# A change to a kernel

A Trainium2 kernel in Tile for eight cores. Each change is traced through the code before it is run; then its result is given, and at the end why.

## The inputs

From the reference program:

~~~python
D_MODEL = 2048
BATCH = 1
SEQ = 256
DEPTH = 1
DIFF_HEADS = 8
DIFF_HEAD_DIM = 64
DIFF_V_DIM = 2 * DIFF_HEAD_DIM
DIFF_WIDTH = DIFF_HEADS * DIFF_V_DIM
SWA_Q_HEADS = 16
SWA_KV_HEADS = 4
SWA_GROUP = SWA_Q_HEADS // SWA_KV_HEADS
SWA_HEAD_DIM = 64
SWA_WIDTH = SWA_Q_HEADS * SWA_HEAD_DIM
SWA_KV_WIDTH = SWA_KV_HEADS * SWA_HEAD_DIM
WINDOW = 128
Q_BLOCK = 128
D_FF = 5504
NORM_EPS = 1e-6
N_BRANCHES = 2
NEG_INF = -1e30
COL_SIZES = (DIFF_WIDTH, DIFF_WIDTH, DIFF_WIDTH, SWA_WIDTH, SWA_KV_WIDTH, SWA_KV_WIDTH, N_BRANCHES * D_MODEL)
IN_COLS = DIFF_WIDTH * 3 + SWA_WIDTH + 2 * SWA_KV_WIDTH + N_BRANCHES * D_MODEL
kernel_name = "hybrid_diffattn_swa_sink_gated_macaron"
_drawn_inputs = setup_float32
def setup_float32(seed: int = 0) -> dict:
    key = jax.random.key(0)
    ks = jax.random.split(key, 20)
    f32 = jnp.float32
    def w(k, shape, fan_in):
        return jax.random.normal(k, shape, f32) * (fan_in ** -0.5)
    def gain(k, dim):
        return 1.0 + 0.02 * jax.random.normal(k, (DEPTH, dim), f32)
    return {
        "x": jax.random.normal(ks[0], (BATCH, SEQ, D_MODEL), f32),
        "ffn1_norm_pre": gain(ks[1], D_MODEL),
        "ffn1_w_in": w(ks[2], (DEPTH, D_MODEL, 2 * D_FF), D_MODEL),
        "ffn1_w_out": w(ks[3], (DEPTH, D_FF, D_MODEL), D_FF),
        "ffn1_norm_post": gain(ks[4], D_MODEL),
        "mix_norm_pre": gain(ks[5], D_MODEL),
        "w_in": w(ks[6], (DEPTH, D_MODEL, IN_COLS), D_MODEL),
        "diff_lambda": 0.1 * jax.random.normal(ks[7], (DEPTH, 4, DIFF_HEAD_DIM), f32),
        "diff_subln": gain(ks[8], DIFF_V_DIM),
        "swa_sinks": 0.5 * jax.random.normal(ks[9], (DEPTH, SWA_Q_HEADS), f32),
        "w_branch_diff": w(ks[10], (DEPTH, DIFF_WIDTH, D_MODEL), DIFF_WIDTH),
        "w_branch_swa": w(ks[11], (DEPTH, SWA_WIDTH, D_MODEL), SWA_WIDTH),
        "w_out": w(ks[12], (DEPTH, D_MODEL, D_MODEL), D_MODEL),
        "mix_norm_post": gain(ks[13], D_MODEL),
        "ffn2_norm_pre": gain(ks[14], D_MODEL),
        "ffn2_w_in": w(ks[15], (DEPTH, D_MODEL, 2 * D_FF), D_MODEL),
        "ffn2_w_out": w(ks[16], (DEPTH, D_FF, D_MODEL), D_FF),
        "ffn2_norm_post": gain(ks[17], D_MODEL),
    }
def setup_float32(seed=0):
    import zlib
    import numpy as np
    out = dict(_drawn_inputs(seed))
    spreads = {}
    factors = {'ffn1_norm_pre': 3.036,
     'ffn1_norm_post': 4.606,
     'diff_subln': 11.218,
     'swa_sinks': 17.708,
     'mix_norm_post': 10.917,
     'ffn2_norm_pre': 18.579,
     'ffn2_norm_post': 117.278}
    for name, (base, spread) in spreads.items():
        noise = np.random.default_rng([zlib.crc32(name.encode()), seed]).standard_normal(out[name].shape)
        drawn = base * np.exp(spread * noise) if base else spread * noise
        out[name] = __import__('jax').numpy.asarray(drawn.astype(out[name].dtype))
    for name, factor in factors.items():
        out[name] = (out[name] * factor).astype(out[name].dtype)
    return out
def setup_inputs():
    return {k: jnp.asarray(v).astype(jnp.bfloat16) for k, v in setup_float32(0).items()}
~~~

## The kernel

This version passes the check below.

~~~python
import math
import numpy as np
import concourse.bass as bass
from concourse import mybir
BF = mybir.dt.bfloat16
F32 = mybir.dt.float32
ACT = mybir.ActivationFunctionType
OP = mybir.AluOpType
AX = mybir.AxisListType
ET = mybir.EngineType
P = 128
NKT = 16
def pos(k):
    return (k % 2) * 8 + k // 2
DFF = 688
NJ = 6
EPS = 1e-6
ALL8 = ("core_a", "core_b", "hbm")
def input_shard_spec():
    return {
        "ffn1_w_out": (None, ALL8, None),
        "ffn2_w_out": (None, ALL8, None),
        "w_branch_diff": (None, None, ALL8),
        "w_branch_swa": (None, None, ALL8),
        "w_out": (None, ALL8, None),
        "swa_sinks": (None, ALL8),
    }
def _dist_table():
    import ml_dtypes
    i = np.arange(P)[:, None]
    j = np.arange(P)[None, :]
    prev, diag = P + i - j, i - j
    far = 1e30
    own = np.where(diag >= 0, diag, far)
    return np.concatenate([prev, own, np.where(prev < 128, prev, far), own], 1).astype(ml_dtypes.bfloat16)
def _slopes():
    out = np.zeros((8, 4), np.float32)
    for r in range(8):
        out[r, 0] = -(2.0 ** (-8.0 * (r + 1) / 8))
        for h in range(2):
            out[r, 1 + h] = -np.float32(2.0 ** (-8.0 * (2 * r + h + 1) / 16))
    return out
def _consts_bf():
    import ml_dtypes
    c = np.zeros((P, 400), np.float32)
    c[:, 0:128] = np.eye(P)
    c[:, 128:256] = 1.0
    for p in range(P):
        c[p, 256 + p % 16] = 1.0
    e = np.zeros((P, 8, P), np.float32)
    for c_ in range(8):
        for p in range(P):
            e[p, c_, c_ * 16 + p % 16] = 1.0
    return np.concatenate([c[:, :272], e.reshape(P, 1024)], 1).astype(ml_dtypes.bfloat16)
def _own_sel():
    import ml_dtypes
    c = np.zeros((8, P, 16), np.float32)
    for r in range(8):
        for t in range(16):
            c[r, 16 * r + t, t] = 1.0
    return c.reshape(8 * P, 16).astype(ml_dtypes.bfloat16)
def kernel(tc, ins, outs):
    nc = tc.nc
    pid = nc.partition_id()
    out = outs[0]
    dist_d = nc.inline_tensor(_dist_table(), name="dist_tab")
    slope_d = nc.inline_tensor(_slopes(), name="slope_tab")
    cbf_d = nc.inline_tensor(_consts_bf(), name="const_bf")
    own_d = nc.inline_tensor(_own_sel(), name="own_sel")
    G8 = [list(range(8))]
    x = ins["x"]
    with (
        tc.sbuf_pool(name="per", bufs=1) as per,
        tc.sbuf_pool(name="wk", bufs=2) as wk,
        tc.psum_pool(name="ps", bufs=1) as ps,
        tc.manual_schedule(engines={ET.PE, ET.Activation, ET.DVE, ET.SP, ET.Pool}),
    ):
        def pa(dtype=F32):
            return ps.tile([P, 512 if dtype == F32 else 1024], dtype, tag="a", bufs=6, name="pa")
        def po(dtype=F32):
            return ps.tile([P, 512 if dtype == F32 else 1024], dtype, tag="o", bufs=2, name="po")
        loads = []
        def ld(out, in_, depth=None):
            d = nc.sync.dma_start(out=out, in_=in_)
            if depth is not None and len(loads) >= depth:
                tc.add_manual_dep(d.ins, loads[-depth].ins.name,
                                  mybir.DependencyInfo(mybir.DependencyClass.Sync, mybir.DependencyReason.DATA),
                                  reason="bounded load queue")
            loads.append(d)
        cbf = per.tile([P, 1296], BF, name="cbf")
        graw = per.tile([80, 128], BF, name="graw")
        xr = [per.tile([P, 2048], BF, name=f"xr{h}") for h in range(2)]
        W1 = [per.tile([P, 2, DFF], BF, name=f"w1_{k}") for k in range(NKT)]
        WR = per.tile([P, NKT, 2, 64], BF, name="wr")
        W2 = [per.tile([P, 2048], BF, name=f"w2_{j}") for j in range(NJ)]
        bias = per.tile([P, 3, 256], F32, name="bias")
        own = per.tile([P, 16], BF, name="own")
        dist = per.tile([P, 2, 256], BF, name="dist")
        slopes = per.tile([P, 4], F32, name="slopes")
        subln = per.tile([P, 128], BF, name="subln")
        lamr = per.tile([P, 256], BF, name="lamr")
        snk = per.tile([P, 2], BF, name="snk")
        WM = [per.tile([P, 4, 1152], BF, name=f"wm{g}") for g in range(4)]
        WO = per.tile([P, 2, 2048], BF, name="wo")
        gains = per.tile([P, 96], F32, name="gains")
        gperm = per.tile([P, 96], F32, name="gperm")
        gpp = per.tile([P, 2, 16], F32, name="gpp")
        gfin = per.tile([P, 256], BF, name="gfin")
        XT = [per.tile([P, NKT, P], BF, name=f"xt{h}") for h in range(2)]
        RB = [per.tile([P, P], F32, name=f"rb{h}") for h in range(2)]
        RR0 = [per.tile([P, 1], F32, name=f"rr{h}") for h in range(2)]
        XRES = [per.tile([P, NKT, 16], F32, name=f"xres{h}") for h in range(2)]
        identf = per.tile([P, P], F32, name="identf")
        onesf = per.tile([P, P], F32, name="onesf")
        modf = per.tile([P, P], F32, name="modf")
        cst = per.tile([P, 4], F32, name="cst")
        KT = per.tile([P, 2, 2, P], BF, name="kt_all")
        QZ = [per.tile([P, 4, P], BF, name=f"qz{h}") for h in range(2)]
        VV = per.tile([P, 2, 192], BF, name="vv")
        GT = [per.tile([P, 4, P], F32, name=f"gt{h}") for h in range(2)]
        RCV = [per.tile([P, 2048], BF, name=f"rcv{h}") for h in range(2)]
        HB = [per.tile([P, 2048], BF, name=f"hb{h}") for h in range(2)]
        OBT = [per.tile([P, 2048], BF, name=f"ob{h}") for h in range(2)]
        RBX = [[per.tile([P, P], F32, name=f"rbx{s}{h}") for h in range(2)] for s in range(2)]
        OB = [t[:].rearrange("p (r f) -> p r f", r=8) for t in OBT]
        FB = HB
        YP = xr
        WB = [XT[i][:].rearrange("p k t -> p (k t)").rearrange("p (r c) -> p r c", r=8) for i in range(2)]
        ident, ones, sel = cbf[:, 0:128], cbf[:, 128:256], cbf[:, 256:272]
        selc = cbf[:, 272:1296].rearrange("p (c m) -> p c m", c=8)
        wz = WO[:, 0, 0:512]
        nc.vector.memset(wz, 0.0)
        def warm(n):
            o = po()
            for _ in range(n):
                nc.tensor.matmul(o[:], wz[:, 0:P], wz, start=True, stop=True)
        def warm2():
            o = po()
            for _ in range(2):
                nc.tensor.matmul(o[:, 0:256], ident, cbf[:, 0:256], start=True, stop=True)
        nc.scalar.dma_start(out=graw[0:16, :], in_=ins["ffn1_norm_pre"][0, :].rearrange("(k d) -> k d", k=16))
        ld(cbf[:, 0:272], cbf_d[:, 0:272])
        for q in range(2):
            ld(xr[0][:, q * 1024:(q + 1) * 1024], x[0, 0:128, q * 1024:(q + 1) * 1024])
        for i, n in enumerate(["ffn1_norm_post", "mix_norm_pre", "mix_norm_post", "ffn2_norm_pre"]):
            nc.scalar.dma_start(out=graw[16 * i + 16:16 * i + 32, :], in_=ins[n][0, :].rearrange("(k d) -> k d", k=16))
        nc.scalar.preload_act_table_set("natural_log_exp_and_others")
        HT = [per.tile([P, NJ, P], BF, name=f"ht{h}") for h in range(2)]
        nc.gpsimd.memset(WR[:, :, :, 48:64], 0.0)
        nc.gpsimd.memset(W2[5][:, :], 0.0)
        for h in range(2):
            nc.gpsimd.memset(HT[h][:, 5, :], 0.0)
        for h in range(2):
            nc.gpsimd.memset(QZ[h][:].rearrange("p a t -> p (a t)"), 0.0)
        def load_w1(name, depth, mid=None):
            src = ins[name][0].rearrange("k (g c) -> k g c", g=2)
            for k in range(NKT):
                if depth is None:
                    ld(W1[k][:], src[k * P:(k + 1) * P, :, bass.ds(pid * DFF, DFF)])
                else:
                    for g in range(2):
                        ld(W1[k][:, g, :], src[k * P:(k + 1) * P, g, bass.ds(pid * DFF, DFF)], depth(k))
                if mid and k in mid:
                    mid[k]()
        def pack_rem(k):
            nc.gpsimd.tensor_copy(WR[:, k, :, 0:48], W1[k][:, :, 640:DFF])
        def load_w2(name, depth):
            w = 1024 if depth is None else 512
            for q in range(2048 // w):
                for j in range(NJ):
                    n = min(P, DFF - j * P)
                    cs = slice(q * w, q * w + w)
                    ld(W2[j][:n, cs], ins[name][0, j * P:j * P + n, cs], depth)
        def load_x1():
            ld(xr[1][:], x[0, 128:256, :])
            ld(own[:], own_d[bass.ds(pid * P, P), :])
        load_w1("ffn1_w_in", None, {1: load_x1})
        load_w2("ffn1_w_out", None)
        wi = ins["w_in"][0]
        half = pid // 2
        D, DG, DB = 6, 6, 5
        def load_small():
            ld(slopes[:], slope_d[bass.ds(pid, 1), :].broadcast_to([P, 4]))
            ld(dist[:].rearrange("p a b -> p (a b)"), dist_d[:, :])
        def load_qkv():
            for g in range(4):
                if g == 2:
                    load_small()
                rows = wi[g * 512:(g + 1) * 512, :].rearrange("(k p) c -> p k c", p=P)
                for k in range(4):
                    n = 4 if g < 2 else 2
                    for s in range(0, 4, n):
                        ld(WM[g][:, k, 128 * s:128 * (s + n)].rearrange("p (s c) -> p s c", s=n),
                           rows[:, k, 1024 * s:1024 * (s + n)].rearrange("p (s c) -> p s c", s=n)[:, :, bass.ds(pid * 128, 128)], 4 if g < 2 else 6)
                for s in range(2):
                    ld(WM[g][:, :, 512 + 64 * s:576 + 64 * s], rows[:, :, bass.ds(half * 64 + (4096 + 256 * s), 64)], D)
        def load_gates():
            for s in range(2):
                for g in range(4):
                    rows = wi[g * 512:(g + 1) * 512, :].rearrange("(k p) c -> p k c", p=P)
                    for k in range(0, 4, 2):
                        ld(WM[g][:, k:k + 2, 640 + 256 * s:896 + 256 * s],
                           rows[:, k:k + 2, bass.ds(pid * 256 + (4608 + 2048 * s), 256)], DG)
        def load_branch():
            for i, n in enumerate(["w_branch_diff", "w_branch_swa"]):
                for q in range(4):
                    ld(WB[i][:, 2 * q:2 * q + 2, :], ins[n][0, 256 * q:256 * q + 256, :].rearrange("(k p) c -> p k c", p=P), DB)
            for q in range(4):
                for j in range(2):
                    ld(WO[:, j, q * 512:(q + 1) * 512], ins["w_out"][0, j * P:(j + 1) * P, q * 512:(q + 1) * 512], DB)
        def load_late_small():
            ld(cbf[:, 272:1296], cbf_d[:, 272:1296], D)
            for c in range(8):
                ld(gfin[16 * c:16 * c + 16, :], ins["ffn2_norm_post"][0:1, 256 * c:256 * c + 256].broadcast_to([16, 256]), D)
        load_qkv()
        ld(lamr[:], ins["diff_lambda"].rearrange("o a d -> o (a d)").broadcast_to([P, 256]))
        ld(snk[:], ins["swa_sinks"][0:1, :].broadcast_to([P, 2]))
        ld(subln[:], ins["diff_subln"][0:1, :].broadcast_to([P, 128]))
        load_gates()
        GN = {n: i for i, n in enumerate(["pre1", "post1", "prem", "postm", "pre2"])}
        G1 = gains[:, 0:16]
        def gq(n):
            return gperm[:, 16 * GN[n]:16 * GN[n] + 16]
        for i, v in enumerate([EPS, math.log(0.5), math.log(0.8)]):
            nc.vector.memset(cst[:, i:i + 1], v)
        LB = {1.0: 0.0, 0.5: cst[:, 1:2], 0.8: cst[:, 2:3]}
        def rpow(dst, src, n, post):
            nc.scalar.activation(dst, src, ACT.Ln, bias=cst[:, 0:1], scale=1.0 / n)
            nc.scalar.activation(dst, dst, ACT.Exp, bias=LB[post], scale=-0.5)
        def sigm(dst, src):
            nc.vector.tensor_scalar(src, src, -43.0, None, OP.max)
            nc.scalar.activation(dst, src, ACT.Exp, scale=-1.0)
            nc.scalar.activation(dst, dst, ACT.Ln, bias=1.0)
            nc.scalar.activation(dst, dst, ACT.Exp, scale=-1.0)
        warm(7)
        gp = po(BF)
        nc.tensor.transpose(gp[:, 0:16], graw[0:16, :], ident[0:16, 0:16])
        nc.vector.tensor_copy(gains[:, 0:16], gp[:, 0:16])
        def gains_rest():
            gp = po(BF)
            nc.tensor.transpose(gp[:, 0:80], graw[:], ident[0:80, 0:80])
            nc.vector.tensor_copy(gains[:, 16:80], gp[:, 16:80])
            nc.vector.tensor_copy(gperm[:, 0:80].rearrange("p (n j c) -> p n j c", n=5, j=2), gains[:, 0:80].rearrange("p (n c j) -> p n j c", n=5, j=2))
            nc.vector.tensor_tensor(gpp[:, 0, :], gq("post1"), gq("prem"), OP.mult)
            nc.vector.tensor_tensor(gpp[:, 1, :], gq("postm"), gq("pre2"), OP.mult)
        def stage0_t(h):
            for q in range(2):
                tp = po(BF)
                for k in range(8):
                    kk = q * 8 + k
                    nc.tensor.transpose(tp[:, k * P:(k + 1) * P], xr[h][:, kk * P:(kk + 1) * P], ident)
                for q2 in range(2):
                    ks = slice(q * 8 + q2 * 4, q * 8 + q2 * 4 + 4)
                    nc.vector.tensor_tensor(
                        XT[h][:, ks, :], tp[:, q2 * 512:(q2 + 1) * 512].rearrange("p (k t) -> p k t", k=4),
                        G1[:, ks].unsqueeze(2).broadcast_to([P, 4, P]), OP.mult)
        def stage0_ss(h):
            ss = wk.tile([P, 1], F32, name="ss0")
            nc.scalar.activation(WO[:, h, :], xr[h][:], ACT.Square, accum_out=ss[:])
            rpow(RR0[h][:], ss[:], 2048, 1.0)
            return ss
        def stage0_s(h):
            dg = wk.tile([P, P], F32, tag="dg", bufs=1, name="dg")
            nc.vector.tensor_scalar(dg[:], identf[:], RR0[h][:], None, OP.mult)
            rp = po()
            nc.tensor.matmul(rp[:, 0:128], onesf[:], dg[:], start=True, stop=True)
            nc.scalar.copy(RB[h][:], rp[:, 0:128])
            op_ = po()
            for k in range(NKT):
                nc.tensor.matmul(op_[:, pos(k) * 16:(pos(k) + 1) * 16], xr[h][:, k * P:(k + 1) * P], own[:], start=True, stop=True)
            nc.scalar.copy(XRES[h][:].rearrange("p k t -> p (k t)"), op_[:, 0:256])
        class FfnIn:
            def __init__(self, h, xsrc):
                self.x = xsrc
                self.hT = HT[h]
                self.b = [pa() for _ in range(3)]
            def k(self, k):
                for t in range(10):
                    nc.tensor.matmul(
                        self.b[t // 4][:, (t % 4) * P:(t % 4 + 1) * P], W1[k][:, t % 2, (t // 2) * P:(t // 2 + 1) * P], self.x(k),
                        start=(k == 0 and t % 4 == 0), stop=(k == NKT - 1), skip_group_check=True)
            def rem(self):
                for k in range(NKT):
                    nc.tensor.matmul(self.b[2][:, 2 * P:3 * P], WR[:, k].rearrange("p g c -> p (g c)"), self.x(k),
                                     start=False, stop=(k == NKT - 1), skip_group_check=True)
            def silu(self, rb):
                hT = self.hT
                parts = []
                for b in range(2):
                    v = self.b[b][:].rearrange("p (j g t) -> p j g t", j=2, g=2)
                    parts.append((v[:, :, 0, :], v[:, :, 1, :], hT[:, 2 * b:2 * b + 2, :], P, 2))
                v = self.b[2][:].rearrange("p (j t) -> p j t", j=4)
                parts.append((v[:, 0:1, :], v[:, 1:2, :], hT[:, 4:5, :], P, 1))
                parts.append((v[0:48, 2:3, :], v[64:112, 2:3, :], hT[0:48, 5:6, :], 48, 1))
                def fin(i, g1, th):
                    gg, uu, hh, n, c = parts[i]
                    nc.vector.tensor_tensor(th[:n], th[:n], g1[:n], OP.mult)
                    nc.vector.tensor_tensor(hh, uu, th[:n], OP.mult)
                prev = None
                gs = wk.tile([P, 4, P], F32, tag="k2a", bufs=1, name="gs")
                ts = wk.tile([P, 4, P], F32, tag="k2b", bufs=1, name="ts")
                for i, (gg, uu, hh, n, c) in enumerate(parts):
                    if i < 2:
                        g1, th = gs[:, 2 * i:2 * i + 2, :], ts[:, 2 * i:2 * i + 2, :]
                    else:
                        g1 = wk.tile([P, c, P], F32, tag=f"g1{i}", bufs=1, name="g1")
                        th = wk.tile([P, c, P], F32, tag=f"th{i}", bufs=1, name="th")
                    nc.vector.tensor_tensor(g1[:n], gg, rb[:n, :].unsqueeze(1).broadcast_to([n, c, P]), OP.mult)
                    sigm(th[:n], g1[:n])
                    if prev:
                        fin(*prev)
                    prev = (i, g1, th)
                    yield
                fin(*prev)
                yield
        with tc.collective(replica_groups=G8, shared_outs=[t[:] for t in [*RCV, *HB, *OBT, *RBX[0], *RBX[1]]], sems=26) as cc:
            sems = list(cc.sems)
            def send(dst, src, **kw):
                s = sems.pop(0)
                inc = cc.remote_dma_broadcast_einops(dst, src, remote_sem=s, **kw)
                cc.wait_inc(s, inc, acquire=[dst])
            RRX = {}
            def project(h, lhs, rhs, nk, rr, alloc, dve=True):
                yp = YP[h]
                sc = rr if rr is not None else 1.0
                for c in range(8):
                    cs = slice(c * 256, c * 256 + 256)
                    o = alloc()
                    for j in range(nk):
                        nc.tensor.matmul(o[:, 0:256], lhs(j), rhs(j)[:, cs], start=(j == 0), stop=(j == nk - 1))
                        if j < nk - 1:
                            yield
                    if c % 2 == 0 and dve:
                        nc.vector.tensor_scalar(yp[:, cs], o[:, 0:256], sc, None, OP.mult)
                    else:
                        RRX["ev", h] = nc.scalar.mul(yp[:, cs], o[:, 0:256], sc)
                    if c in (5, 7):
                        hs = slice(0, 1536) if c == 5 else slice(1536, 2048)
                        send(RCV[h][:, hs], yp[:, hs], rearrange="R (S p) f -> S (R p) f")
                    yield
            def ffn_out(h, hT, rr):
                return project(h, lambda j: hT[:, j, :], lambda j: W2[j][:, :], NJ, rr, pa)
            def colsum(src):
                sq = wk.tile([P, 256], BF, tag="sq", name="sq")
                nc.scalar.activation(sq[:], src, ACT.Square)
                return sq
            def colsum_mm(sq):
                sp = po()
                for k in range(NKT):
                    nc.tensor.matmul(sp[:, 0:16], ones, sq[:, k * 16:(k + 1) * 16], start=(k == 0), stop=(k == NKT - 1))
                return sp
            def b16(v):
                return v.unsqueeze(1).broadcast_to([P, NKT, 16])
            def bk(v):
                return v.unsqueeze(2).broadcast_to([P, NKT, 16])
            def chain(s, h, post, pre, scale):
                rcv = RCV[h]
                xgp = wk.tile([P, NKT, 16], F32, tag="xgp", name="xgp")
                nc.gpsimd.tensor_tensor(xgp[:], XRES[h][:], bk(gq(pre)), OP.mult)
                q3 = wk.tile([P, NKT, 3, 16], BF, tag="q3", bufs=1, name="q3")
                nc.gpsimd.tensor_tensor(q3[:, :, 2, :], XRES[h][:], XRES[h][:], OP.mult)
                yield
                yt = po()
                for k in range(NKT):
                    nc.tensor.matmul(yt[:, pos(k) * 16:(pos(k) + 1) * 16], rcv[:, k * P:(k + 1) * P], sel, start=True, stop=True)
                y3 = yt[:, 0:256].rearrange("p (k t) -> p k t", k=NKT)
                sq = colsum(yt[:, 0:256])
                yield
                yg = wk.tile([P, NKT, 16], F32, tag="yg", bufs=1, name="yg")
                nc.vector.tensor_tensor(yg[:], y3, bk(gpp[:, s, :]), OP.mult)
                yx = wk.tile([P, NKT, 16], F32, tag="yx", bufs=1, name="yx")
                nc.vector.tensor_tensor(yx[:], y3, bk(gq(post)), OP.mult)
                yield
                sp = colsum_mm(sq)
                r = wk.tile([P, 16], F32, tag="r", name="r")
                rpow(r[:], sp[:, 0:16], 2048, scale)
                nc.vector.tensor_tensor(yg[:], yg[:], b16(r[:]), OP.mult)
                hn = wk.tile([P, NKT, 16], BF, tag="hn", name="hn")
                nc.vector.tensor_tensor(hn[:], yg[:], xgp[:], OP.add)
                send(HB[h][:].rearrange("p (r f) -> p r f", r=8), hn[:].rearrange("p k t -> p (k t)"), repeat="R p f -> S p R f")
                yield
                nc.scalar.activation(q3[:, :, 1, :], yx[:], ACT.Square)
                nc.vector.tensor_tensor(q3[:, :, 0, :], yx[:], XRES[h][:], OP.mult)
                yield
                s3 = po()
                for k in range(NKT):
                    nc.tensor.matmul(s3[:, 0:48], ones, q3[:, k].rearrange("p a t -> p (a t)"), start=(k == 0), stop=(k == NKT - 1))
                sm = wk.tile([P, P], F32, tag="dg", bufs=1, name="sm")
                nc.scalar.copy(sm[:, 0:48], s3[:, 0:48])
                u = wk.tile([P, 16], F32, tag="u", name="u")
                nc.gpsimd.tensor_tensor(u[:], sm[:, 16:32], r[:], OP.mult)
                nc.gpsimd.tensor_tensor(u[:], u[:], sm[:, 0:16], OP.add)
                nc.gpsimd.tensor_tensor(u[:], u[:], sm[:, 0:16], OP.add)
                nc.gpsimd.tensor_tensor(u[:], u[:], r[:], OP.mult)
                nc.gpsimd.tensor_tensor(u[:], u[:], sm[:, 32:48], OP.add)
                nc.gpsimd.tensor_scalar(u[:], u[:], 0.0, None, OP.max)
                r2 = wk.tile([P, 16], F32, tag="r2", name="r2")
                rpow(r2[:], u[:], 2048, 1.0)
                send(RBX[s][h][:].rearrange("p (r f) -> p r f", r=8), r2[:], repeat="R p f -> S p R f")
                nc.gpsimd.tensor_tensor(yx[:], yx[:], b16(r[:]), OP.mult)
                nc.gpsimd.tensor_tensor(XRES[h][:], yx[:], XRES[h][:], OP.add)
                yield
                rp = po()
                nc.tensor.matmul(rp[:, 0:1], RBX[s][h][0:1, :], onesf[0:1, 0:1], start=True, stop=True)
                rr = wk.tile([P, 2], F32, tag=f"rrx{s}", name="rr")
                nc.scalar.copy(rr[:, 0:1], rp[:, 0:1])
                nc.scalar.mul(rr[:, 1:2], rp[:, 0:1], 0.125)
                RRX[s, h] = rr
                yield
            def final_res(h):
                xt = pa()
                for j in range(2):
                    nc.tensor.transpose(xt[:, j * P:(j + 1) * P], XRES[h][:, j * 8:(j + 1) * 8, :].rearrange("p k t -> p (k t)"), identf[:])
                xf = wk.tile([P, NKT, 16], F32, tag="xgp", name="xf")
                nc.scalar.copy(xf[:].rearrange("p k t -> p (k t)"), xt[:, 0:256])
                return xf
            OUTC = ((0, 6), (6, 8))
            def final_norm(h, xf):
                rcv = RCV[h]
                yt = pa()
                for c in range(8):
                    nc.tensor.matmul(yt[:, 0:256], selc[:, c, :], rcv[:, c * 256:(c + 1) * 256], start=(c == 0), stop=(c == 7))
                jq = wk.tile([P, 256], BF, tag="sq", name="jq")
                sf = wk.tile([P, 1], F32, tag="sf", name="sf")
                RRX["sq", h] = nc.scalar.activation(jq[:], yt[:, 0:256], ACT.Square, accum_out=sf[:])
                yg = wk.tile([P, 256], F32, tag="yg", bufs=1, name="ygf")
                nc.vector.tensor_tensor(yg[:], yt[:, 0:256], gfin[:], OP.mult)
                yield
                sp = pa()
                nc.tensor.matmul(sp[:, 0:1], modf[:], sf[:], start=True, stop=True)
                r = wk.tile([P, 1], F32, tag="rf", name="rf")
                rpow(r[:], sp[:, 0:1], 2048, 0.5)
                xff = xf[:].rearrange("p k t -> p (k t)")
                xo = wk.tile([P, 256], BF, tag="xo", name="xo")
                nc.vector.scalar_tensor_tensor(xo[:], yg[:], r[:], xff, OP.mult, OP.add)
                for q in range(2):
                    c0, c1 = OUTC[q]
                    send(FB[h][:, c0 * 256:c1 * 256], xo[16 * c0:16 * c1, :], repeat="R (c t) f -> S (R t) (c f)", sizes={"c": c1 - c0})
                    if h == 1:
                        store(1, q)
                yield
            def store(h, q, after=None):
                cs = slice(OUTC[q][0] * 256, OUTC[q][1] * 256)
                d = nc.sync.dma_start(out=out[0, h * P:(h + 1) * P, cs], in_=FB[h][:, cs])
                if after is not None:
                    tc.add_manual_dep(d.ins, after.ins.name,
                                      mybir.DependencyInfo(mybir.DependencyClass.Sync, mybir.DependencyReason.DATA),
                                      reason="store behind the last exchange")
            def hsrc(h):
                return lambda k: HB[h][:].rearrange("p (r f) -> p r f", r=8)[:, :, pos(k) * 16:(pos(k) + 1) * 16]
            def wm(k):
                return WM[k // 4][:, k % 4, :]
            def mix_unit(o, col, h):
                hs = hsrc(h)
                for k in range(NKT):
                    nc.tensor.matmul(o, wm(k)[:, col:col + P], hs(k), start=(k == 0), stop=(k == NKT - 1))
                    if k == 7:
                        yield
            QV = {}
            def qkv_k(h):
                hs = hsrc(h)
                kk, qq, v = pa(), pa(), pa()
                QV[h] = kk
                cols = [(kk, 0, 128), (qq, 0, 0), (kk, P, 512), (qq, P, 384), (v, 0, 256)]
                for k in range(NKT):
                    for t, o, c in cols:
                        nc.tensor.matmul(t[:, o:o + P], wm(k)[:, c:c + P], hs(k), start=(k == 0 and o == 0), stop=(k == NKT - 1), skip_group_check=True)
                    if k < NKT - 1:
                        yield
                vt = wk.tile([P, 2, P], BF, tag="vt", name="vt")
                QV[h, 3] = vt
                for c in range(4):
                    ps_ = slice(64 * (c % 2), 64 * (c % 2) + 64)
                    nc.scalar.copy(QZ[h][ps_, c, :], qq[ps_, (c // 2) * P:(c // 2 + 1) * P])
                nc.scalar.copy(vt[:, 0, :], v[:, 0:128])
                yield
            def k_evac(h):
                kk = QV[h]
                rb = RBX[0][h]
                nc.vector.tensor_tensor(KT[:, 0, h, :], kk[:, 0:P], rb[:], OP.mult)
                nc.vector.tensor_tensor(KT[0:64, 1, h, :], kk[0:64, P:2 * P], rb[0:64, :], OP.mult)
                nc.vector.tensor_tensor(KT[64:128, 1, h, :], kk[0:64, P:2 * P], rb[0:64, :], OP.mult)
                nc.vector.tensor_copy(QV[h, 3][64:128, 1, :], kk[64:128, P:2 * P])
            def v_tr(h):
                vt = QV[h, 3]
                vp = po(BF)
                nc.tensor.transpose(vp[:, 0:P], vt[:, 0, :], ident)
                nc.tensor.transpose(vp[:, P:P + 64], vt[64:128, 1, :], ident[64:128, 64:128])
                nc.scalar.mul(VV[:, h, :], vp[:, 0:192], RRX[0, h][:, 0:1])
            GP = {}
            def gates(h):
                hs = hsrc(h)
                for q in range(2):
                    g = pa()
                    GP[h, q] = g
                    for k in range(NKT):
                        for i in range(2):
                            c = 640 + (2 * q + i) * P
                            nc.tensor.matmul(g[:, i * P:(i + 1) * P], wm(k)[:, c:c + P], hs(k), start=(k == 0 and i == 0), stop=(k == NKT - 1), skip_group_check=True)
                        if k % 4 == 3:
                            yield
            def g_mul(h, q):
                rbb = RBX[0][h][:].unsqueeze(1).broadcast_to([P, 2, P])
                gt = GT[h][:, 2 * q:2 * q + 2, :]
                nc.vector.tensor_tensor(gt, GP[h, q][:, 0:2 * P].rearrange("p (a t) -> p a t", a=2), rbb, OP.mult)
                nc.vector.tensor_scalar(gt, gt, -43.0, None, OP.max)
            def g_sig(h, order):
                f = ((ACT.Exp, dict(scale=-1.0)), (ACT.Ln, dict(bias=1.0)), (ACT.Exp, dict(scale=-1.0)))
                n = [0, 0]
                for q in order:
                    gt = GT[h][:, 2 * q:2 * q + 2, :]
                    nc.scalar.activation(gt, gt, f[n[q]][0], **f[n[q]][1])
                    n[q] += 1
                    yield
            def attention(h):
                W = P * (h + 1)
                nb = h + 1
                bs = slice(256 - W, 256)
                pp = wk.tile([P, 4, 256], BF, tag="k2a", bufs=1, name="pp")
                den = wk.tile([P, 4], F32, tag="den", name="den")
                nm = wk.tile([P, 4], F32, tag="nm", name="nm")
                for br in range(2):
                    s = pa()
                    s3 = s[:, 0:2 * W].rearrange("p (c k) -> p c k", c=2)
                    kk = KT[:, br, 0:nb, :].rearrange("p b t -> p (b t)")
                    for c in range(2):
                        nc.tensor.matmul(s3[:, c, :], QZ[h][:, 2 * br + c, :], kk, start=True, stop=True)
                    sb = wk.tile([P, 2, 256], F32, tag="sb", name="sb")
                    bb = bias[:, 0:1, bs].broadcast_to([P, 2, W]) if br == 0 else bias[:, 1:3, bs]
                    nc.vector.scalar_tensor_tensor(sb[:, :, 0:W], s3, RRX[0, h][:, 1:2], bb, OP.mult, OP.add)
                    nmb = nm[:, 2 * br:2 * br + 2]
                    nc.vector.tensor_reduce(nmb, sb[:, :, 0:W], axis=AX.X, op=OP.max, negate=True)
                    if br == 1:
                        nc.vector.tensor_tensor(nmb, nmb, nsnk[:], OP.min)
                        es = wk.tile([P, 2], F32, tag="es", name="es")
                        nc.vector.tensor_tensor(es[:], snkf[:], nm[:, 2:4], OP.add)
                    yield
                    for c in range(2):
                        i = 2 * br + c
                        nc.scalar.activation(pp[:, i, 0:W], sb[:, c, 0:W], ACT.Exp, bias=nm[:, i:i + 1], accum_out=den[:, i:i + 1])
                    if br == 1:
                        nc.scalar.activation(es[:], es[:], ACT.Exp)
                    yield
                tp = [None, None]
                aT = wk.tile([P, 8, P], BF, tag="k2b", bufs=1, name="aT")
                n = 2 * nb * P
                for br in range(2):
                    tp = pa(BF)
                    for c in range(2):
                        for b in range(nb):
                            o = (c * nb + b) * P
                            nc.tensor.transpose(tp[:, o:o + P], pp[:, 2 * br + c, b * P:(b + 1) * P], ident)
                    dst = aT[:, 2 * br * nb:2 * (br + 1) * nb, :].rearrange("p a t -> p (a t)")
                    if br == 0:
                        nc.vector.tensor_copy(dst, tp[:, 0:n])
                    else:
                        nc.scalar.copy(dst, tp[:, 0:n])
                        nc.vector.tensor_tensor(den[:, 2:4], den[:, 2:4], es[:], OP.add)
                        rec = wk.tile([P, 4], F32, tag="rec", name="rec")
                        nc.vector.reciprocal(rec[:], den[:])
                        nc.vector.tensor_tensor(rec[:, 1:2], rec[:, 1:2], nlam[:], OP.mult)
                    yield
                o = po()
                for c in range(4):
                    lo, hi, vs = ((0, 128, slice(0, 128)), (128, 256, slice(0, 128)), (256, 320, slice(128, 192)), (320, 384, slice(128, 192)))[c]
                    for b in range(nb):
                        nc.tensor.matmul(o[:, lo:hi], aT[:, c * nb + b, :], VV[:, b, vs], start=(b == 0), stop=(b == nb - 1))
                yield
                t1 = wk.tile([P, P], F32, tag="t1", bufs=1, name="t1")
                nc.scalar.mul(t1[:], o[:, 128:256], rec[:, 1:2])
                od = wk.tile([P, P], F32, tag="od", bufs=1, name="od")
                nc.vector.scalar_tensor_tensor(od[:], o[:, 0:128], rec[:, 0:1], t1[:], OP.mult, OP.add)
                jk = wk.tile([P, P], F32, tag="jk", bufs=1, name="jk")
                so = wk.tile([P, 1], F32, tag="so", name="so")
                nc.scalar.activation(jk[:], od[:], ACT.Square, accum_out=so[:])
                on = wk.tile([P, 256], BF, tag="on", name="on")
                for c in range(2):
                    nc.vector.tensor_scalar(on[:, 128 + 64 * c:192 + 64 * c], o[:, 256 + 64 * c:320 + 64 * c], rec[:, 2 + c:3 + c], None, OP.mult)
                yield
                ro = wk.tile([P, 1], F32, tag="ro", name="ro")
                rpow(ro[:], so[:], 128, 0.8)
                nc.vector.scalar_tensor_tensor(on[:, 0:128], od[:], ro[:], subln[:], OP.mult, OP.mult)
                yield
                tq = po(BF)
                for c in range(2):
                    nc.tensor.transpose(tq[:, c * P:(c + 1) * P], on[:, c * P:(c + 1) * P], ident)
                oT = wk.tile([P, 256], BF, tag="oT", name="oT")
                nc.vector.tensor_copy(oT[:], tq[:, 0:256])
                send(OB[h], oT[:], repeat="R p f -> S p R f")
                yield
            ZT = {}
            def branch(h, alloc):
                b = alloc()
                for br in range(2):
                    for m in range(2):
                        i = 2 * br + m
                        for r in range(8):
                            nc.tensor.matmul(b[:, i * P:(i + 1) * P], WB[br][:, r, m * P:(m + 1) * P],
                                             OB[h][:, r, br * P:(br + 1) * P], start=(r == 0), stop=(r == 7))
                zz = wk.tile([P, 2, 256], F32, tag="sb", name="zz")
                nc.vector.tensor_tensor(zz[:].rearrange("p a t -> p (a t)"), b[:], GT[h][:].rearrange("p a t -> p (a t)"), OP.mult)
                zT = wk.tile([P, 2, P], BF, tag="zT", name="zT")
                nc.vector.tensor_tensor(zT[:].rearrange("p a t -> p (a t)"), zz[:, 0, :], zz[:, 1, :], OP.add)
                ZT[h] = zT
            def w_out(h, alloc, dve=True):
                return project(h, lambda j: ZT[h][:, j, :], lambda j: WO[:, j, :], 2, None, alloc, dve)
            def drain(g):
                for _ in g:
                    pass
            def adv(g, n=1):
                for _ in range(n):
                    next(g)
            stage0_t(0)
            nc.vector.tensor_copy(identf[:], ident)
            nc.vector.tensor_copy(onesf[:], ones)
            stage0_ss(0)
            fa = FfnIn(0, lambda k: XT[0][:, k, :])
            fb = FfnIn(1, lambda k: XT[1][:, k, :])
            for k in range(NKT):
                pack_rem(k)
            for k in range(10):
                fa.k(k)
                if k == 1:
                    stage0_t(1)
                    stage0_ss(1)
                if k == 6:
                    stage0_s(0)
                if k == 7:
                    gains_rest()
                if k == 9:
                    stage0_s(1)
                if k >= 2:
                    fb.k(k - 2)
            for k in range(10, NKT):
                fa.k(k)
            fa.rem()
            drain(fa.silu(RB[0]))
            for k in range(8, NKT):
                fb.k(k)
            fb.rem()
            load_branch()
            load_w1("ffn2_w_in", lambda k: 4 if k < 7 else 3)
            oA = ffn_out(0, fa.hT, RR0[0][:])
            sB = fb.silu(RB[1])
            adv(sB, 2)
            adv(oA, 12)
            adv(sB, 1)
            adv(oA, 12)
            adv(sB, 2)
            adv(oA, 24)
            cA = chain(0, 0, "post1", "prem", 0.5)
            next(cA)
            lamf = per.tile([P, 2, 64], F32, name="lamf")
            lv = lamr[:].rearrange("p (a b d) -> p a b d", a=2, b=2)
            lam2 = per.tile([P, 2], F32, name="lam2")
            lame = per.tile([P, 2], F32, name="lame")
            nlam = per.tile([P, 1], F32, name="nlam")
            snkf = per.tile([P, 2], F32, name="snkf")
            nsnk = per.tile([P, 2], F32, name="nsnk")
            def make_bias():
                for i in range(3):
                    nc.gpsimd.tensor_scalar(bias[:, i, :], dist[:, min(i, 1), :], slopes[:, i:i + 1], None, OP.mult)
            def small_consts():
                nc.vector.tensor_tensor(lamf[:], lv[:, :, 0, :], lv[:, :, 1, :], OP.mult)
                nc.vector.tensor_reduce(lam2[:], lamf[:], axis=AX.X, op=OP.add)
                nc.scalar.activation(lame[:], lam2[:], ACT.Exp)
                nc.vector.scalar_tensor_tensor(nlam[:], lame[:, 1:2], -0.2, lame[:, 0:1], OP.add, OP.subtract)
                nc.vector.tensor_copy(snkf[:], snk[:])
                nc.vector.tensor_scalar(nsnk[:], snk[:], -1.0, None, OP.mult)
                nc.vector.tensor_copy(modf[:].rearrange("p (c t) -> p c t", c=8), sel.unsqueeze(1).broadcast_to([P, 8, 16]))
            def run(seq):
                for w in seq.split():
                    n, _, c = w.partition("*")
                    for _ in range(int(c or 1)):
                        st = STEP[n]
                        if callable(st):
                            st()
                        else:
                            next(st)
            oB = ffn_out(1, fb.hT, RR0[1][:])
            cB = chain(0, 1, "post1", "prem", 0.5)
            cA1 = chain(1, 0, "postm", "pre2", 1.0)
            cB1 = chain(1, 1, "postm", "pre2", 1.0)
            def tail_loads():
                load_w2("ffn2_w_out", DB)
                load_late_small()
            F = {}
            def fstep(h):
                if h not in F:
                    F[h] = [FfnIn(h, hsrc(h)), 0]
                f = F[h]
                f[0].k(f[1])
                if h == 0 and f[1] < 10:
                    pack_rem(f[1])
                f[1] += 1
            def pack_rest():
                for k in range(10, NKT):
                    pack_rem(k)
            STEP = dict(
                oB=oB, cA=cA, cB=cB, cA1=cA1, cB1=cB1, W2=tail_loads, consts=small_consts,
                qA=qkv_k(0), qB=qkv_k(1), aA=attention(0), aB=attention(1), gA=gates(0), gB=gates(1),
                kA=lambda: k_evac(0), kB=lambda: k_evac(1),
                vA=lambda: v_tr(0), vB=lambda: v_tr(1),
                mA0=lambda: g_mul(0, 0), mA1=lambda: g_mul(0, 1), mB0=lambda: g_mul(1, 0), mB1=lambda: g_mul(1, 1),
                eA=g_sig(0, (0, 1, 0, 1, 0, 1)), eB=g_sig(1, (0, 1, 0, 1, 0, 1)), wm=warm2, pack=pack_rest, bias=make_bias,
                brA=lambda: branch(0, pa), brB=lambda: branch(1, po),
                wA=w_out(0, pa), wB=w_out(1, pa),
                fa=lambda: fstep(0), fb=lambda: fstep(1),
            )
            run("""
                oB*17 cA cA oB*5 cA cA oB*26 cA W2 cB
                bias qA*10 cB cB wm qA*2 cB wm qA*4 cA
                kA consts wm aA*4 gA*2 qB*2 gA aA vA qB aA qB aA cB gA*2 aA gA*2 aA gA aA cB mA0 mA1 eA*6 qB*9 brA qB*3
                kB cB wA*16 aB aB gB*2 aB gB*2 cA1 cA1 cA1 aB aB cA1 aB vB gB*2 aB aB aB gB*2 fa*2 aB cA1 mB0 mB1 eB*6
                fa*2 cA1 fa*2 brB fa wB*16 cB1 cA1
                fa*2 cB1 cB1 pack fa cB1 fa*2 cB1 cB1 fa*4
            """)
            assert F[0][1] == NKT
            fa, fb, nb = F[0][0], FfnIn(1, hsrc(1)), 0
            fa.rem()
            drain(fa.silu(RBX[1][0]))
            for k in range(nb, NKT):
                fb.k(k)
                if k == 4:
                    run("cB1")
            fb.rem()
            oA = ffn_out(0, fa.hT, RRX[1, 0][:, 0:1])
            sB = fb.silu(RBX[1][1])
            adv(sB, 2)
            adv(oA, 12)
            adv(sB, 1)
            adv(oA, 12)
            adv(sB, 2)
            drain(oA)
            xf0 = final_res(0)
            xf1 = final_res(1)
            oB = ffn_out(1, fb.hT, RRX[1, 1][:, 0:1])
            nA = final_norm(0, xf0)
            nB = final_norm(1, xf1)
            adv(oB, 14)
            next(nA)
            adv(oB, 6)
            next(nA)
            drain(oB)
            for q in range(2):
                store(0, q, RRX["ev", 1])
            next(nB)
            next(nB)
~~~

## The check

Each version is built for the chip and then run in the instruction-level simulator with its race detector on. The run must end, and the outputs must be finite and agree with the reference within bounds. A version can fail by a data race, a semaphore race, a deadlock, NaN or inf, wrong values, a read of memory that it has not written, or a refusal by the build. The simulator fills memory that was never written with NaN and refuses most reads of bytes that still belong to an earlier tile. Tile gives a tile its slot at its first write; tiles of one tag take their slots in the order in which the code first writes them, while other ready work may be reordered; a deadlock over slots is found when the kernel is built.

## Change 1, to the kernel above

~~~diff
--- before.py
+++ after.py
@@ -639,7 +639,7 @@
                 fb.k(k)
             fb.rem()
             load_branch()
-            load_w1("ffn2_w_in", lambda k: 4 if k < 7 else 3)
+            load_w1("ffn2_w_in", lambda k: 4 if k < 10 else 3)
             oA = ffn_out(0, fa.hT, RR0[0][:])
             sB = fb.silu(RB[1])
             adv(sB, 2)
@@ -660,13 +660,14 @@
             def make_bias():
                 for i in range(3):
                     nc.gpsimd.tensor_scalar(bias[:, i, :], dist[:, min(i, 1), :], slopes[:, i:i + 1], None, OP.mult)
+            def sink_consts():
+                nc.vector.tensor_copy(snkf[:], snk[:])
+                nc.vector.tensor_scalar(nsnk[:], snk[:], -1.0, None, OP.mult)
             def small_consts():
                 nc.vector.tensor_tensor(lamf[:], lv[:, :, 0, :], lv[:, :, 1, :], OP.mult)
                 nc.vector.tensor_reduce(lam2[:], lamf[:], axis=AX.X, op=OP.add)
                 nc.scalar.activation(lame[:], lam2[:], ACT.Exp)
                 nc.vector.scalar_tensor_tensor(nlam[:], lame[:, 1:2], -0.2, lame[:, 0:1], OP.add, OP.subtract)
-                nc.vector.tensor_copy(snkf[:], snk[:])
-                nc.vector.tensor_scalar(nsnk[:], snk[:], -1.0, None, OP.mult)
                 nc.vector.tensor_copy(modf[:].rearrange("p (c t) -> p c t", c=8), sel.unsqueeze(1).broadcast_to([P, 8, 16]))
             def run(seq):
                 for w in seq.split():
@@ -702,18 +703,18 @@
                 kA=lambda: k_evac(0), kB=lambda: k_evac(1),
                 vA=lambda: v_tr(0), vB=lambda: v_tr(1),
                 mA0=lambda: g_mul(0, 0), mA1=lambda: g_mul(0, 1), mB0=lambda: g_mul(1, 0), mB1=lambda: g_mul(1, 1),
-                eA=g_sig(0, (0, 1, 0, 1, 0, 1)), eB=g_sig(1, (0, 1, 0, 1, 0, 1)), wm=warm2, pack=pack_rest, bias=make_bias,
+                eA=g_sig(0, (0, 1, 0, 1, 0, 1)), eB=g_sig(1, (0, 1, 0, 1, 0, 1)), wm=warm2, pack=pack_rest, sink=sink_consts, bias=make_bias,
                 brA=lambda: branch(0, pa), brB=lambda: branch(1, po),
                 wA=w_out(0, pa), wB=w_out(1, pa),
                 fa=lambda: fstep(0), fb=lambda: fstep(1),
             )
             run("""
                 oB*17 cA cA oB*5 cA cA oB*26 cA W2 cB
-                bias qA*10 cB cB wm qA*2 cB wm qA*4 cA
-                kA consts wm aA*4 gA*2 qB*2 gA aA vA qB aA qB aA cB gA*2 aA gA*2 aA gA aA cB mA0 mA1 eA*6 qB*9 brA qB*3
+                bias qA*10 cB cB wm qA*2 cB qA*4 cA
+                kA wm aA*2 sink aA*2 gA*2 qB*2 gA aA vA qB aA qB consts aA cB gA*2 aA gA*2 aA gA aA cB mA0 mA1 eA*6 qB*9 brA qB*3
                 kB cB wA*16 aB aB gB*2 aB gB*2 cA1 cA1 cA1 aB aB cA1 aB vB gB*2 aB aB aB gB*2 fa*2 aB cA1 mB0 mB1 eB*6
-                fa*2 cA1 fa*2 brB fa wB*16 cB1 cA1
-                fa*2 cB1 cB1 pack fa cB1 fa*2 cB1 cB1 fa*4
+                fa*2 cA1 fa*2 brB fa*2 wB*16 cB1 cA1
+                fa*3 cB1 cB1 fa cB1 pack fa*2 cB1 fa*2
             """)
             assert F[0][1] == NKT
             fa, fb, nb = F[0][0], FfnIn(1, hsrc(1)), 0
@@ -721,7 +722,7 @@
             drain(fa.silu(RBX[1][0]))
             for k in range(nb, NKT):
                 fb.k(k)
-                if k == 4:
+                if k in (0, 5):
                     run("cB1")
             fb.rem()
             oA = ffn_out(0, fa.hT, RRX[1, 0][:, 0:1])
~~~

### Trace

1. Hunks in the diff's order.
 - `load_w1("ffn2_w_in", ...)`: the depth becomes 4 for k = 7, 8, 9. It touches the SP load queue, `W1` and the manual dependencies built from `loads[-depth]`.
 - `sink_consts` is split out of `small_consts`. It takes the two Vector writes of `snkf` and `nsnk` ([128, 2] F32, pool `per`). `small_consts` keeps `lamf`, `lam2`, `lame`, `nlam` and `modf`.
 - `STEP` gains `sink=sink_consts`.
 - The run string drops one `wm` (a `po` tile). It puts `sink` between the second and third `aA`, moves `consts` to much later, and changes the grouping of `fa`, `cB1` and `pack`.
 - The loop over `fb.k(k)` runs `cB1` at k = 0 and k = 5 instead of at k = 4 only.

2. Load depth. For k = 7 with g = 0, the new DMA waits on `loads[-4]` instead of `loads[-3]`, which is an older entry already in the list. Could that form a cycle? Every dependency points backwards in `loads`, and all of these loads are issued from `nc.sync`, so no load waits on a later one. The write to `W1[k]` against the earlier `fa.k`, `fb.k` and `pack_rem` reads is a tile dependency that the depth does not alter. Closed.

3. Count of `attention(0)` steps. Its yields are: 1 after br 0 scores and maximum; 2 after br 0 exponentials; 3 after br 1 scores and the sink operations; 4 after br 1 exponentials and `es`; 5 after br 0 transposes; 6 after br 1 transposes with the reciprocal work; 7 after the `VV` matmuls; 8 after `on`; 9 after `ro`; 10 after the send.

4. Does `sink` come before its readers? The readers are in step 3: `nc.vector.tensor_tensor(nmb, nmb, nsnk[:], OP.min)` and `nc.vector.tensor_tensor(es[:], snkf[:], nm[:, 2:4], OP.add)`. The string reads `kA wm aA*2 sink aA*2`, so steps 1 and 2 run, then both writes, then step 3. The source `snk` is loaded by `ld(snk[:], ...)` well before. Both writes are Vector copies or scalars with SBUF operands, unchanged in form. Tile tracks the read after write. Closed by the position of `sink`.

5. Does `consts` come before its readers? `small_consts` writes `nlam` with `nc.vector.scalar_tensor_tensor(nlam[:], lame[:, 1:2], -0.2, lame[:, 0:1], OP.add, OP.subtract)`. The reader is in the second `for br in range(2)` loop, at br == 1: `nc.vector.tensor_tensor(rec[:, 1:2], rec[:, 1:2], nlam[:], OP.mult)`. By step 3 that is the sixth `aA`.
 The new string, counted: `aA*2` gives 1 and 2; `sink`; `aA*2` gives 3 and 4; `gA*2 qB*2 gA aA` gives 5; `vA qB aA` gives 6; `qB consts aA` gives `consts` and then 7. The sixth `aA` is therefore traced before `consts`.

6. Check of the count, since an error of one would reverse the finding. After yield 4 the next resume leaves the first loop, sets `tp = [None, None]`, allocates `aT`, and runs br = 0: transposes, `nc.vector.tensor_copy(dst, ...)`, yield. That is step 5. The following resume runs br = 1: transposes, `nc.scalar.copy(dst, ...)`, the `den` addition, `reciprocal`, and the `nlam` multiply, then yields. That is step 6. The `nlam` read does not wait for step 7. In the old string `consts` stood before the first `aA`, so the order was right there.

7. Does another instruction write `nlam` earlier? `nlam = per.tile([P, 1], F32, name="nlam")` only declares it, and no memset names it. The single writer is in `small_consts`, and `consts` appears once in the run string, with no other call. The read is the first access to those bytes in program order, so dependency tracking has no earlier write to attach. At most it makes the later write wait for the read.
 Could the scheduler move the write ahead? The kernel uses `tc.manual_schedule` over all five engines, and both instructions are Vector ones traced read first. Moving the write ahead would break a write after read on the same tile. The read therefore meets a tile with no slot or content yet: `nlam` takes its slot only at its first write.

8. Consequence. `rec[:, 1:2]` would be multiplied by unwritten memory, then used in `nc.scalar.mul(t1[:], o[:, 128:256], rec[:, 1:2])`. NaN downstream would be a later sign of the same fault; the unwritten read is met first. The other `small_consts` result, `modf`, is first read in `final_norm`, far later, so that one closes.

9. Removed `wm`. `warm2` allocates one `po` tile and writes 256 columns with no reader. With one fewer, later `po` tiles still take slots at their first writes. No wait that other work needs goes with the removed matmuls. Closed.

10. `fa` total. New: `fa*2` on the `kB` line; `fa*2`, `fa*2`, `fa*2` on the next, making 8; then `fa*3 fa fa*2 fa*2`, which adds 8 and gives 16. `assert F[0][1] == NKT` holds. Each `fstep(0)` below 10 packs its own `k`, and `pack` fills 10 to 15 before `fa.rem()`. All sixteen `WR` blocks are written before `rem` reads them. Closed.

11. `cB1` total. `chain` yields seven times. New: 1 on the `brB` line, then 2 gives 3, then 1 gives 4, then 1 gives 5; k = 0 gives 6 and k = 5 gives 7. The `HB[1]` send is in step 4, before `fb.k(0)` reads `hsrc(1)`. Step 6 sends `RBX[1][1]` and step 7 sets `RRX[1, 1]`; both come before `fb.silu(RBX[1][1])` and `ffn_out(1, fb.hT, RRX[1, 1][:, 0:1])`. The send count is unchanged, so `sems` does not run short. The open `fb` accumulation sits in `pa` tiles, while the chain's matmuls use `po` tiles, so no `first_mm` of one clears the other's bank: the Trainium skill's PSUM page limits that clearing to the bank and quadrants written. Closed.

12. Weighing. Steps 2, 4, 9, 10 and 11 close. Step 5, confirmed by 6 and 7, does not: the sixth step of `attention(0)` reads `nlam` before its only writer is issued, on every core and on every schedule. The forecast is a read of memory that was never written; NaN and a refusal while building are less likely forms of the same fault.

Verdict before the run: it reads memory that it has not written, or goes out of bounds (chance of passing: 3 in 100).

### Result

The version read memory that it had not written, or went out of bounds.

~~~text
concourse.bass_interp.WorkerFailure: Worker process crashed during simulation: 1 (exit code 1), 3 (exit code 1), 4 (exit code 1), 5 (exit code 1), 6 (exit code 1), 7 (exit code 1), 8 (exit code 1)
Worker 1 raised RuntimeError: Attempt to read data for sbuf tensor nlam_972 (id: 100) accessed memory that's uninitialized
(The other workers' errors are in this exception's `raised`, and on stderr.)
~~~

## Trying a fix

Step 5 found this: worker 1's message names `nlam_972`, the `nlam` tile that the sixth `aA` reads before `consts` writes it. A repair must trace `consts` before that `aA`; the slot just before it keeps the change's late placement.

~~~diff
--- before.py
+++ after.py
@@ -712,5 +712,5 @@
                 oB*17 cA cA oB*5 cA cA oB*26 cA W2 cB
                 bias qA*10 cB cB wm qA*2 cB qA*4 cA
-                kA wm aA*2 sink aA*2 gA*2 qB*2 gA aA vA qB aA qB consts aA cB gA*2 aA gA*2 aA gA aA cB mA0 mA1 eA*6 qB*9 brA qB*3
+                kA wm aA*2 sink aA*2 gA*2 qB*2 gA aA vA qB consts aA qB aA cB gA*2 aA gA*2 aA gA aA cB mA0 mA1 eA*6 qB*9 brA qB*3
                 kB cB wA*16 aB aB gB*2 aB gB*2 cA1 cA1 cA1 aB aB cA1 aB vB gB*2 aB aB aB gB*2 fa*2 aB cA1 mB0 mB1 eB*6
                 fa*2 cA1 fa*2 brB fa*2 wB*16 cB1 cA1
~~~

The writes of `lamf`, `lam2`, `lame` and `nlam` now all precede the `nlam` multiply, and `sink` still precedes step 3 of `attention(0)`. Only `consts` moves, so the counts stay: 10 `aA`, 16 `fa`, 7 `cB1`. `small_consts` allocates no `wk` or PSUM tile, so no slot moves. The failed run stopped before the new `pack` and `cB1` positions, so a hidden fault there is the remaining risk, though both counts and tile orders hold on paper. Chance of passing: 93 in 100.

The patched version passed the check.

The run confirms that the `nlam` writer placed before the sixth `aA` removes the unwritten read, and the new `pack` and `cB1` positions pass with it; the patched version was not run on a chip. The patch cures the fault. It gives up two tokens of lateness: `consts` now precedes the sixth `aA` and the `qB` after it. Any earlier place in the run string would also put the `nlam` write before its read. No run tested the hunks one by one.

## Why change 1 failed

The deciding rule comes from the code and the check: generator steps are issued in string order, and a read with no earlier write in that order has no producer to wait for, so dependency tracking cannot make it wait for a write traced later. Before the change, `consts` stood between `kA` and the first `aA`, and that position alone protected the read.

A chip would be harmed (not run): `rec[:, 1:2]` would be scaled by leftover SBUF bytes instead of the lambda, and that feeds `t1` and the output.

The trace in hindsight. Step 5 decided it, with the count confirmed in step 6; both recount correctly.

Step 7 overstates: "a tile with no slot or content yet". The missing content is true, but the program was built and the simulator read a placed SBUF tensor, so the missing slot is not borne out and is not the cause.

The other counts hold: ten `attention` steps, sixteen `fa`, seven `cB1`.

The pass of the patched version bears out, for the simulator, the closings of steps 2, 4, 9, 10 and 11, since it keeps those edits together. The split of `sink` passes with them.

To carry over. When a one-off setup step is moved later in a hand-ordered list of generator steps, count the yields of each reader and check, for each tile the setup writes, that the writer's token comes before the step that first reads it.
